# Two transformer blocks with four attention branches and gated feed-forward layers

A Trainium2 kernel in Tile, and a series of changes to it. Each change is traced through the code, then its result is given.

The kernel takes 512 tokens of width 1024 through two transformer blocks with gated feed-forward layers, differential and MLA attention in the first, and Fox and top-128 sparse attention in the second. Most operands are split into `hi` and `lo` parts, and `mm3` issues three TensorE matmuls per product into one PSUM tile, which ScalarE and VectorE evacuate. Many projections, the index scores and attention are Python generators that `weave` can interleave; `pe` advances a modelled clock and runs the callbacks that `later` has put on `agenda`. Tiles share slots by tag, and a slot passes on when the accessors of its earlier tile are done. The order in which the code emits reads and writes of a tile gives the dependencies that order the engines.

## The inputs

The reference program's inputs, by name, type and shape:

~~~text
x: float32 [1, 512, 1024]
positions: int32 [1, 512]
norm_mix_g: float32 [1, 1024]
w_in: float32 [1, 1024, 4256]
b_gate: float32 [1, 2048]
mla_q_norm_g: float32 [1, 384]
mla_w_uq: float32 [1, 384, 768]
mla_kv_norm_g: float32 [1, 256]
mla_w_ukv: float32 [1, 256, 1024]
diff_lambda_q1: float32 [1, 64]
diff_lambda_k1: float32 [1, 64]
diff_lambda_q2: float32 [1, 64]
diff_lambda_k2: float32 [1, 64]
diff_subln_g: float32 [1, 128]
w_branch_mla: float32 [1, 512, 1024]
w_branch_diff: float32 [1, 512, 1024]
w_out: float32 [1, 1024, 1024]
norm_ffn_g: float32 [1, 1024]
w_ffn_gate: float32 [1, 1024, 2816]
w_ffn_up: float32 [1, 1024, 2816]
w_ffn_down: float32 [1, 2816, 1024]
norm_final_g: float32 [1024]
c_2: float32 [1, 1024]
positions_2: int32 [1, 512]
ada_w_2: float32 [1, 1024, 9216]
ada_b_2: float32 [1, 9216]
norm_g_2: float32 [1, 3, 1024]
ffn1_w1_2: float32 [1, 1024, 2816]
ffn1_w3_2: float32 [1, 1024, 2816]
ffn1_w2_2: float32 [1, 2816, 1024]
w_in_2: float32 [1, 1024, 4528]
fox_f_bias_2: float32 [1, 8]
fox_qk_g_2: float32 [1, 2, 64]
dsa_qk_g_2: float32 [1, 2, 64]
w_br_fox_2: float32 [1, 512, 1024]
w_br_dsa_2: float32 [1, 512, 1024]
w_out_2: float32 [1, 1024, 1024]
ffn2_w1_2: float32 [1, 1024, 2816]
ffn2_w3_2: float32 [1, 1024, 2816]
ffn2_w2_2: float32 [1, 2816, 1024]
~~~

## The kernel

This version passes the check below. Parts that the changes do not touch are left out, as marked.

~~~python
import logging
import math
from contextlib import ExitStack
import numpy as np
import concourse.bass as bass
import concourse.tile as tile
from concourse import mybir
from concourse._compat import with_exitstack
F32 = mybir.dt.float32
F32R = mybir.dt.float32r
I32 = mybir.dt.int32
AF = mybir.ActivationFunctionType
OP = mybir.AluOpType
AX = mybir.AxisListType
P = 128
S = 512
NT = S // P
D = 1024
KD = D // P
FF = 2816
KF = FF // P
EPS = 1e-6
BIG = 1.0e30
CHUNK = 64
TOPK = 128
WST, WHL = 3, 3
HEAD, TAIL = 3, 3
LAT1, LAT2 = 1600.0, 3900.0
_VROWS = [("b_gate", 16), ("mla_q_norm_g", 3), ("mla_kv_norm_g", 2),
          ("diff_subln_g", 1), ("norm_ffn_g", 8), ("norm_final_g", 8), ("norm_g_2", 24), ("c_2", 8)]
_VOFF = {}
# ... lines 32 to 35 left out
_VFOX = _o
_VN = _o + 2
# ... lines 38 to 43 left out
C_TRI, C_CAU, C_CHK, C_ONE, C_FR = 0, 128, 640, 768, 896
C_FOX = C_FR + NF1 + NF2
C_SEL = C_FOX + 18
C_N = C_SEL + P
# ... lines 48 to 66 left out
def tile_two_blocks(ctx: ExitStack, tc: tile.TileContext, A: dict, out: bass.AP, dbg=None, stop=None):
    nc = tc.nc
    PE, ACT, DVE, POOL, SP = nc.tensor, nc.scalar, nc.vector, nc.gpsimd, nc.sync
    PSUM = bass.MemoryType.PSUM
    dbg = dbg or {}
    def bc(ap, shape):
        return ap.to_broadcast(shape)
    def flat(name):
        ap = A[name]
        n = 1
        for s in ap.shape:
            n *= s
        return ap.tensor, ap.offset, n
    def rows(name, n0=0, n=None):
        t, o, tot = flat(name)
        n = tot // P if n is None else n
        return bass.AP(tensor=t, offset=o + n0 * P, ap=[[P, n], [1, P]])
    def bcast_rows(name, off, n):
        t, o, _ = flat(name)
        return bass.AP(tensor=t, offset=o + off, ap=[[0, P], [1, n]])
    def dump(name, ap):
        if name in dbg:
            SP.dma_start(dbg[name], ap)
    def mark(n):
        if "marks" in dbg:
            dbg["marks"].append((n, int(nc.get_next_instruction_name().split("-")[1])))
    const = ctx.enter_context(tc.tile_pool(name="const", bufs=1))
    xp = ctx.enter_context(tc.tile_pool(name="xp", bufs=1))
    hp = ctx.enter_context(tc.tile_pool(name="hp", bufs=1))
    wp = ctx.enter_context(tc.tile_pool(name="wp", bufs=1))
    tp = ctx.enter_context(tc.tile_pool(name="tp", bufs=1))
    pp = ctx.enter_context(tc.tile_pool(name="pp", bufs=1, space=PSUM))
    def psd():
        return pp.tile([P, 512], F32, name="psd", tag="d", bufs=4)
    def pst():
        return pp.tile([P, 512], F32, name="pst", tag="tr", bufs=1)
    def pss():
        return pp.tile([P, 512], F32, name="pss", tag="s", bufs=2)
    def pso():
        return pp.tile([P, 512], F32, name="pso", tag="o", bufs=1)
    HALVES = ((0, 256), (256, 512))
    WHOLE = ((0, 512),)
# ... lines 109 to 112 left out
    agenda = []
    def pe(ns):
        clock[0] += ns
        while agenda and agenda[0][0] <= clock[0]:
            agenda.pop(0)[1]()
    def later(ns, f):
        agenda.append((clock[0] + ns, f))
        agenda.sort(key=lambda a: a[0])
    def flush():
        while agenda:
            agenda.pop(0)[1]()
    p0 = ExitStack()
    pre = p0.enter_context(tc.tile_pool(name="pre", bufs=1))
    ident = const.tile([P, P], F32, name="ident")
    SP.dma_start(ident, A["ident"])
    vm = pre.tile([8, P], F32, name="vm")
    ACT.dma_start(vm, rows("norm_mix_g"))
    xN = pre.tile([P, NT, D], F32, name="xN")
# ... lines 131 to 133 left out
    CC = const.tile([P, C_N], F32, name="CC")
    POOL.dma_start(CC, A["consts"])
    dsag = const.tile([P, 2, 64], F32, name="dsag")
    POOL.dma_start(dsag.rearrange("p a b -> p (a b)"), bcast_rows("dsa_qk_g_2", 0, 128))
    foxb = const.tile([P, 8], F32, name="foxb")
# ... lines 139 to 141 left out
    chk = CC[:, C_CHK:C_CHK + P]
    def causal(t):
        return CC[:, C_CAU + 384 - P * t:C_CAU + 512]
    def parts(pool, n, tag, rows_=P, cols_=S):
        return [(pool.tile([rows_, cols_], F32R, name=f"{tag}h{k}", tag=f"{tag}h{k}"),
                 pool.tile([rows_, cols_], F32R, name=f"{tag}l{k}", tag=f"{tag}l{k}")) for k in range(n)]
    mark("setup")
    gm = const.tile([P, 8], F32, name="gm")
# ... lines 150 to 167 left out
    def rsqrt_of(v, n):
        nt_ = tp.tile([P, 3, n], F32, name="nt_", tag=f"nt{n}", bufs=2)
# ... lines 170 to 178 left out
    def rstd_of(ssum, n, width):
        v = tp.tile([P, n], F32, name="v_", tag=f"v{n}", bufs=2)
        DVE.tensor_scalar(v, ssum, 1.0 / width, EPS, op0=OP.mult, op1=OP.add)
        return rsqrt_of(v, n)
    def load_w(W, r0, nk, c0, ncol, eng=None):
        st = wp.tile([P, 1024], F32, name="wst", tag="wst", bufs=WST)
# ... lines 185 to 190 left out
        hi = wp.tile([P, 1024], F32R, name="whi", tag="whi", bufs=WHL)
        lo = wp.tile([P, 1024], F32R, name="wlo", tag="wlo", bufs=WHL)
# ... lines 193 to 196 left out
    def split(kt, m):
        r, k0 = [], 0
        while k0 < kt:
            n = min(m, kt - k0)
            r.append((k0, n))
            k0 += n
        return r
    def col_pieces(W, kt, c0, eng=None):
        n = -(-kt // 8)
        per = -(-kt // n)
        r = []
        for k0, n_ in split(kt, per):
            hi, lo = load_w(W, k0 * P, n_, c0, P, eng)
            r += [(hi[:, k], lo[:, k]) for k in range(n_)]
        return r
    def mm3(ps, a, b, first, last):
        PE.matmul(ps, a[0], b[0], start=first, stop=False)
        PE.matmul(ps, a[0], b[1], start=False, stop=False)
        PE.matmul(ps, a[1], b[0], start=False, stop=last)
    def sl(a, s):
        return a[0][:, s], a[1][:, s]
    def gemm_T(items, acts, kt):
        for W, c0, ev in items:
            ws = col_pieces(W, kt, c0)
            ps = psd()
            for k in range(kt):
                mm3(ps, ws[k], acts[k], k == 0, k == kt - 1)
                if k == kt - 1:
                    ev(ps, 0, S)
                pe(648)
                yield 648
    def gemm_T_halves(items, acts, kt, after=None, k_outer=False):
        ws = [col_pieces(W, kt, c0, POOL if k_outer else None) for W, c0, _ in items]
        for a, b in HALVES:
            s = slice(a, b)
            if k_outer and a == 0:
                pss_ = [psd() for _ in items]
                for k in range(kt):
                    for i in range(len(items)):
                        mm3(pss_[i][:, :b - a], ws[i][k], sl(acts[k], s), k == 0, k == kt - 1)
                        pe(327)
                for i, (_, _, ev) in enumerate(items):
                    ev(pss_[i][:, :b - a], a, b)
            else:
                for i, (_, _, ev) in enumerate(items):
                    ps = psd()
                    for k in range(kt):
                        mm3(ps[:, :b - a], ws[i][k], sl(acts[k], s), k == 0, k == kt - 1)
                        pe(327)
                    ev(ps[:, :b - a], a, b)
            if after:
                after(a, b)
    def gemm_N(*a):
        run(gemm_Ng(*a))
    def gemm_Ng(W, c0, ncol, acts, kt, evac):
        pq = [psd() for _ in range(NT)]
        for k0, nk in split(kt, 1024 // ncol):
            hi, lo = load_w(W, k0 * P, nk, c0, ncol)
            for t in range(NT):
                for k in range(nk):
                    mm3(pq[t][:, :ncol], sl(acts[k0 + k], slice(t * P, (t + 1) * P)), (hi[:, k], lo[:, k]),
                        k0 + k == 0, k0 + k == kt - 1)
                    if k0 + k == kt - 1:
                        evac(pq[t][:, :ncol], t)
                    ns = 3 * max(107.0, ncol / 2.4)
                    pe(ns)
                    yield ns
    def run(g):
        for _ in g:
            pass
    def weave(main, fill):
        debt = 0.0
        for want in main:
            debt += want
            while debt > 0:
                n = next(fill, None)
                if n is None:
                    break
                debt -= n
        run(fill)
    def chain(*gs):
        for g in gs:
            if callable(g):
                g()
            else:
                yield from g
    def bcast_tok(r, cols):
        ps = pss()
        for i, c in enumerate(cols):
            PE.transpose(ps[:, i * P:(i + 1) * P], r[:, c:c + 1].to_broadcast([P, P]), ident)
        return ps
    class Stat:
        def __init__(self, name):
            self.acc = tp.tile([P, S], F32, name="acc" + name, tag="acc" + name, bufs=1)
            self.seen = set()
        def add(self, x, a, b, scale=1.0):
            for a, b, o in ([(a, b, 0)] if b - a <= 256 else [(a, a + 256, 0), (a + 256, b, 256)]):
                xx = x[:, o:o + b - a]
                if a not in self.seen:
                    ACT.activation(self.acc[:, a:b], xx, AF.Square, scale=scale)
                    self.seen.add(a)
                else:
                    sq = tp.tile([P, b - a], F32, name="sq", tag="sq", bufs=2)
                    ACT.activation(sq, xx, AF.Square, scale=scale)
                    DVE.tensor_tensor(self.acc[:, a:b], self.acc[:, a:b], sq, op=OP.add)
        def sums(self, a, b, ps, c0):
            for i in range((b - a) // P):
                s = a + i * P
                PE.matmul(ps[:, c0 + i:c0 + i + 1], self.acc[:, s:s + P], ones[:, 0:1],
                          start=True, stop=True)
    def norm_half(x, R, a, b, g, sh, acts):
        for k in range(KD):
            xn = tp.tile([P, b - a], F32, name="xn", tag="xn", bufs=2)
            hi, lo = acts[k]
            DVE.scalar_tensor_tensor(xn, x[k][:, a:b], g(k), R, op0=OP.mult, op1=OP.mult)
            if sh is None:
                ACT.activation(hi[:, a:b], xn, AF.Copy)
                DVE.tensor_tensor(lo[:, a:b], xn, hi[:, a:b].bitcast(F32), op=OP.subtract)
            else:
                ACT.activation(hi[:, a:b], xn, AF.Identity, bias=sh(k))
                DVE.scalar_tensor_tensor(lo[:, a:b], xn, sh(k), hi[:, a:b].bitcast(F32),
                                         op0=OP.add, op1=OP.subtract)
    def norm_T(x, stat, g, sh):
        acts = parts(hp, KD, "h")
        def half(a, b):
            def first():
                pv = pst()
                stat.sums(a, b, pv, 0)
                r = rstd_of(pv[:, 0:2], 2, D)
                later(LAT2, lambda: second(r))
            def second(r):
                R = bcast_tok(r, (0, 1))
                norm_half(x, R[:, :b - a], a, b, g, sh, acts)
            later(LAT1, first)
        return acts, half
    def apply_rope(ap, x, H, o, half, tab):
# ... lines 333 to 337 left out
        tt = [ap.tile([P, 512], F32, name="rp", tag="sc", bufs=3)[:, :n].rearrange(
# ... lines 339 to 344 left out
        DVE.tensor_tensor(x2, x2, tt[2], op=OP.add)
    def turn(src, rows_, hi, lo, scale=None, bank=psd):
        ps = bank()
        for t in range(NT):
            PE.transpose(ps[:rows_, t * P:(t + 1) * P], src(t), ident)
        if scale is None:
            ACT.activation(hi, ps[:rows_], AF.Copy)
            DVE.tensor_tensor(lo, ps[:rows_], hi.bitcast(F32), op=OP.subtract)
        else:
            ACT.activation(hi, ps[:rows_], AF.Copy, scale=scale)
            DVE.scalar_tensor_tensor(lo, ps[:rows_], scale, hi.bitcast(F32), op0=OP.mult, op1=OP.subtract)
    def head_parts(pool, src, rows_, nm, scale=None, bank=psd):
        hi = pool.tile([P, S], F32R, name=nm + "h", tag=nm + "h", bufs=2)
        lo = pool.tile([P, S], F32R, name=nm + "l", tag=nm + "l", bufs=2)
        turn(src, rows_, hi[:rows_], lo[:rows_], scale, bank)
        return hi, lo
    def attention(ap, maps, fill):
        n = len(maps) * NT
        qk, st, ex_late, exs = {}, {}, [], {}
        def prep(m):
            if m < len(maps):
                p = maps[m]["prep"]
                qk[m] = p() if p else qk[m - 1]
                if maps[m]["extra"]:
                    ex_late.append((m, maps[m]["extra"]))
        def scores(i):
            m, t = divmod(i, NT)
            M = maps[m]
            q, k = qk[m]
            w = P * (t + 1)
            qs = slice(t * P, (t + 1) * P)
            st[i] = [one_map(M, m, t, q, k, w, qs, *r) for r in zip(M["rows"], M["sums"])]
            if "pair" in M:
                M["pair"](t, *(sc[:, :w] for sc in st[i]))
            st[i] = st[i][0]
        def one_map(M, m, t, q, k, w, qs, rows, sums):
            r0, r1 = rows
            ps = pss()
            PE.matmul(ps[:, :w], q[0][r0:r1, qs], k[0][r0:r1, :w], start=True, stop=False)
# ... lines 384 to 389 left out
            if ex is not None:
                PE.matmul(ps[:, :w], ex[0][:, qs], ex[1][:, :w], start=False, stop=True)
            pe(3 * max(107.0, w / 2.4))
            sc = ap.tile([P, S], F32, name="sc", tag="sc", bufs=3)
            mn = ap.tile([P, 1], F32, name="mn", tag="mn", bufs=4)
            DVE.tensor_tensor_reduce(sc[:, :w], ps[:, :w], M["mask"](t), scale=1.0, scalar=3.0e38,
                                     op0=OP.add, op1=OP.min, accum_out=mn)
            ACT.activation(sc[:, :w], sc[:, :w], AF.Exp, bias=mn, scale=-1.0,
                           accum_out=sums[:, t:t + 1])
            return sc
        def turned(i):
            t = i % NT
            w = P * (t + 1)
            pt = pst()
            for j in range(t + 1):
                PE.transpose(pt[:, j * P:(j + 1) * P], st[i][:, j * P:(j + 1) * P], ident)
            pe(107.0 * (t + 1))
            pT = ap.tile([P, S], F32, name="pT", tag="pT", bufs=2)
            (ACT.copy if t % 2 else DVE.tensor_copy)(pT[:, :w], pt[:, :w])
            st[i] = pT
        po = {}
        def values(i):
            m, t = divmod(i, NT)
            M = maps[m]
            if t == 0:
                po[m] = pso()
            pT = st.pop(i)
            for j in range(t + 1):
                PE.matmul(M["po"](po[m], t), pT[:, j * P:(j + 1) * P], M["V"](j), start=j == 0, stop=j == t)
            pe(213.0 * (t + 1))
            if t == NT - 1:
                M["done"](po.pop(m))
        prep(0)
        for i in range(n + 2):
            if i < n:
                scores(i)
            yield fill * 0.5
            if 0 <= i - 1 < n:
                turned(i - 1)
            if i % NT == 1 and i < n:
                prep(i // NT + 1)
            yield fill * 0.25
            if 0 <= i - 2 < n:
                values(i - 2)
            yield fill * 0.25
    MOD = const.tile([P, 72], F32, name="MOD")
    ada = A["ada_w_2"][0]
    ada_state = {"i": 0}
    def ada_group(fp):
# ... lines 439 to 442 left out
        acc = fp.tile([P, 512], F32, name="ada", tag="ada", bufs=2)
        for q in range(4):
            st = wp.tile([P, 1024], F32, name="wst", tag="wst", bufs=WST)
            v = st.rearrange("p (k c) -> p k c", k=2)
            SP.dma_start(v, ada[q * 256:q * 256 + 256, i * 512:i * 512 + 512].rearrange("(k p) c -> p k c", p=P))
            for k in range(2):
                kc = cond[:, 2 * q + k:2 * q + k + 1]
                if q + k == 0:
                    DVE.tensor_scalar(acc, v[:, k], kc, None, op0=OP.mult)
                else:
                    DVE.scalar_tensor_tensor(acc, v[:, k], kc, acc, op0=OP.mult, op1=OP.add)
        v = fp.tile([P, 512], F32, name="ada", tag="ada", bufs=2)
        DVE.transpose(v, acc)
        g = i % 6
        if g == 0:
            ada_state["sums"] = fp.tile([P, 96], F32, name="ada_red", tag="ada_red", bufs=2)
        ada_red = ada_state["sums"]
        DVE.tensor_reduce(ada_red[:, 16 * g:16 * g + 16], v.rearrange("p (c j) -> p c j", j=32), axis=AX.X, op=OP.add)
        def columns():
# ... lines 462 to 470 left out
        if g == 5:
            later(9000, columns)
    def ffn(x, acts, w1, w3, w2, gate, stat_add, after, tick=None):
        with tc.tile_pool(name="ffn", bufs=1, reuse_waits="tile") as fp:
            hid = parts(fp, KF, "f")
            sil = {}
            def ev_gate(m):
                def ev(ps, a, b):
                    if a == 0:
                        sil[m] = fp.tile([P, S], F32, name="sil", tag="sil", bufs=2)
                    ACT.activation(sil[m][:, a:b], ps, AF.Silu)
                return ev
            def ev_up(m):
                def ev(ps, a, b):
                    hf = fp.tile([P, b - a], F32, name="hf", tag="hf", bufs=2)
                    DVE.tensor_tensor(hf, ps, sil[m][:, a:b], op=OP.mult)
                    hi, lo = hid[m]
                    ACT.activation(hi[:, a:b], hf, AF.Copy)
                    DVE.tensor_tensor(lo[:, a:b], hf, hi[:, a:b].bitcast(F32), op=OP.subtract)
                return ev
# ... lines 491 to 498 left out
            def ev_down(m):
                def ev(ps, a, b):
                    if gate is None:
                        DVE.tensor_tensor(x[m][:, a:b], ps, x[m][:, a:b], op=OP.add)
                    else:
                        DVE.scalar_tensor_tensor(x[m][:, a:b], ps, gate(m), x[m][:, a:b],
                                                 op0=OP.mult, op1=OP.add)
                    stat_add(m, a, b)
                return ev
# ... lines 508 to 510 left out
    s0 = const.tile([P, NT], F32, name="s0")
    for t in range(NT):
        sqj = pre.tile([P, D], F32, name="sqj", tag="sqj", bufs=1)
        ACT.activation(sqj, xN[:, t], AF.Square, accum_out=s0[:, t:t + 1])
    r0 = const.tile([P, NT], F32, name="r0")
    DVE.tensor_copy(r0, rstd_of(s0, NT, D))
    def sumsq_heads(x, H, dim, pool, n=NT):
        ss = tp.tile([P, n * H], F32, name="ss", tag=f"ss{n * H}", bufs=2)
        per = min(n, max(1, 512 // (H * dim)))
        for t in range(0, n, per):
            sq = pool.tile([P, 512], F32, name="sqh", tag="pT", bufs=2)
            v = sq[:, :per * H * dim].rearrange("p (t h d) -> p t h d", t=per, h=H)
            ACT.activation(v, x[:, t:t + per], AF.Square)
            DVE.tensor_reduce(ss[:, t * H:(t + per) * H].rearrange("p (t h) -> p t h", t=per), v,
                              axis=AX.X, op=OP.add)
        return ss
    def gate_items(W, c0, dst, bias, R=None):
        def mk(m):
            def ev(ps, a, b):
                d = dst(m)[:, a:b]
                if R is not None:
                    DVE.tensor_tensor(d, ps, R[:, a:b], op=OP.mult)
                    ACT.activation(d, d, AF.Tanh, scale=0.5, bias=bias(m))
                else:
                    ACT.activation(d, ps, AF.Tanh, scale=0.5)
            return ev
        return [(W, c0 + m * P, mk(m)) for m in range(KD)]
    def merge_first(t2):
        def mk(m):
            def ev(ps, a, b):
                d = t2[m][:, a:b]
                DVE.scalar_tensor_tensor(d, d, 1.0, ps, op0=OP.add, op1=OP.mult)
            return ev
        return mk
    nB = 10
    def merge(ap, t1, t2, mg):
        def mk(m):
            def ev(ps, a, b):
                sm = ap.tile([P, S], F32, name="sm", tag="sc", bufs=3)
                DVE.scalar_tensor_tensor(sm, t1[m], 1.0, ps, op0=OP.add, op1=OP.mult)
                DVE.tensor_tensor(sm, sm, t2[m], op=OP.add)
                hi = ap.tile([P, S], F32R, name="mgh", tag="T2", bufs=8)
                lo = ap.tile([P, S], F32R, name="mgl", tag="B", bufs=nB)
                ACT.activation(hi, sm, AF.Copy)
                DVE.tensor_tensor(lo, sm, hi.bitcast(F32), op=OP.subtract)
                mg.append((hi, lo))
# ... lines 557 to 560 left out
    with tc.tile_pool(name="a1", bufs=1, reuse_waits="tile") as ap:
        sums = ap.tile([P, 64], F32, name="sums")
        rs = ap.tile([P, 64], F32, name="rs")
        v1 = ap.tile([P, P], F32, name="v1", tag="T2", bufs=8)
        v2 = ap.tile([P, P], F32, name="v2", tag="T2", bufs=8)
# ... lines 566 to 573 left out
        pi = ap.tile([8, P], I32, name="pi", tag="T2", bufs=8)
        POOL.dma_start(pi[0:4, :], rows("positions"))
        POOL.dma_start(pi[4:8, :], rows("positions_2"))
        lamv = ap.tile([P, 4, 64], F32, name="lamv", tag="T2", bufs=8)
# ... lines 578 to 580 left out
        PJ = ap.tile([P, NT, 1568], F32, name="PJ", tag="PJ")
        def ev_pj(g):
            def ev(ps, t):
                ACT.activation(PJ[:, t, 392 * g:392 * g + 392], ps, AF.Copy, scale=r0[:, t:t + 1])
            return ev
        gemm_N(w_in, o1, 392, h, KD, ev_pj(0))
        mark("tables")
        VC = const.tile([P, 128 + 72 + 8], F32, name="VC")
# ... lines 589 to 591 left out
        pf = ap.tile([8, P], F32, name="pf", tag="T2", bufs=8)
# ... lines 593 to 597 left out
        def col(name, k=0):
            o = _VOFF[name] + k
            return VC[:, o:o + 1]
        derived = const.tile([P, 32], F32, name="derived")
# ... lines 602 to 611 left out
        NFA = NF1 + NF2
        rope = const.tile([P, 2, NT, NFA], F32, name="rope")
        ang = ap.tile([P, NT, NFA], F32, name="ang", tag="T2", bufs=8)
# ... lines 615 to 617 left out
        kk = ap.tile([P, NT, NFA], F32, name="kk", tag="T2", bufs=8)
        MAGIC = 12582912.0
# ... lines 620 to 631 left out
        def table(o, half):
            return rope[:, 0, :, o:o + half], rope[:, 1, :, o:o + half]
        lam4 = const.tile([P, 4], F32, name="lam4")
        lj = ap.tile([P, 64], F32, name="lj", tag="T2", bufs=8)
# ... lines 636 to 645 left out
        R0 = ap.tile([P, S], F32, name="R0")
        ACT.copy(R0, bcast_tok(r0, range(NT)))
        mark("ropediff")
        krN = ap.tile([P, NT, 1, 32], F32, name="krN")
# ... lines 650 to 657 left out
        B = lambda nm: ap.tile([P, S], F32R, name=nm, tag="B", bufs=nB)
        t2 = [ap.tile([P, S], F32, name=f"t2_{m}", tag="T2", bufs=8) for m in range(KD)]
        oTd = [(xp.tile([P, S], F32R, name=f"odh{k}", tag=f"x{2 * k}"),
                xp.tile([P, S], F32R, name=f"odl{k}", tag=f"x{2 * k + 1}")) for k in range(4)]
        def mk_diff(hh):
            s0_, s1_ = (sums[:, 8 * hh + 4 * i:8 * hh + 4 * i + 4] for i in range(2))
            r0_, r1_ = (rs[:, 8 * hh + 4 * i:8 * hh + 4 * i + 4] for i in range(2))
            def prep():
                q = head_parts(ap, lambda t: dqN[:, t, 2 * hh:2 * hh + 2].rearrange("p h d -> p (h d)"), P, "q", -0.125)
                k = head_parts(ap, lambda t: dkN[:, t, 2 * hh:2 * hh + 2].rearrange("p h d -> p (h d)"), P, "k")
                return q, k
            def pair(t, p0, p1):
                c = slice(t, t + 1)
                DVE.reciprocal(r1_[:, c], s1_[:, c])
                DVE.scalar_tensor_tensor(r1_[:, c], r1_[:, c], nlam, s0_[:, c], op0=OP.mult, op1=OP.mult)
                DVE.scalar_tensor_tensor(p0, p1, r1_[:, c], p0, op0=OP.mult, op1=OP.add)
            def done(po):
                DVE.reciprocal(r0_, s0_)
                o = ap.tile([P, NT, P], F32, name="odN", tag="oN", bufs=2)
                DVE.tensor_tensor(o, po.rearrange("p (t d) -> p t d", t=NT), r0_[:, :, None].to_broadcast([P, NT, P]),
                                  op=OP.mult)
                rd = rstd_of(sumsq_heads(o[:, :, None, :], 1, P, ap), NT, P)
                DVE.tensor_tensor(o, o, rd[:, :, None].to_broadcast([P, NT, P]), op=OP.mult)
                later(7000, lambda: turn(lambda t: o[:, t], P, oTd[hh][0], oTd[hh][1], g08))
            return dict(prep=prep, rows=[(0, 64), (64, 128)], mask=causal,
                        V=lambda j: dvN[:, j, hh], po=lambda p, t: p[:, t * P:(t + 1) * P],
# ... lines 684 to 688 left out
        def lat_items(c0, n, dst, g, stat):
            def mk(m):
                def ev(ps, a, b):
                    hi, lo = dst[m]
                    stat.add(ps, 0, S)
                    ACT.activation(hi, ps, AF.Copy, scale=col(g, m))
                    DVE.scalar_tensor_tensor(lo, ps, col(g, m), hi.bitcast(F32), op0=OP.mult, op1=OP.subtract)
                return ev
            return [(w_in, c0 + m * P, mk(m)) for m in range(n)]
# ... lines 698 to 706 left out
        vl = ap.tile([P, 8], F32, name="vl")
        r02 = ap.tile([P, 8], F32, name="r02")
# ... lines 709 to 714 left out
        rl = ap.tile([P, 8], F32, name="rl")
# ... lines 716 to 719 left out
        mqk = ap.tile([P, NT, 1536], F32, name="mqk", tag="PJ")
        mqN = mqk[:, :, 0:768].rearrange("p t (h d) -> p t h d", h=8)
        mkN = mqk[:, :, 768:1536].rearrange("p t (h d) -> p t h d", h=8)
        mvN = ap.tile([P, NT, 8, 64], F32, name="mvN")
# ... lines 724 to 727 left out
        def ev_kv(hf):
            def ev(ps, t):
                v = ps.rearrange("p (h d) -> p h d", h=4)
                s = rl[:, 4 + t:5 + t]
                ACT.activation(mkN[:, t, 4 * hf:4 * hf + 4, 0:64], v[:, :, 0:64], AF.Copy, scale=s)
                ACT.activation(mvN[:, t, 4 * hf:4 * hf + 4, :], v[:, :, 64:128], AF.Copy, scale=s)
            return ev
# ... lines 735 to 741 left out
        def t1_of(m):
            while len(t1) <= m:
                t1.append(ap.tile([P, S], F32, name="t1", tag="B", bufs=nB))
            return t1[m]
        oTm = {}
        def pair_done(hh, c, on, oT_at):
            def done(po):
                r = rs[:, c:c + 4]
                DVE.reciprocal(r, sums[:, c:c + 4])
                if hh % 2 == 0:
                    on[hh // 2] = ap.tile([P, NT, 2, 64], F32, name="oN", tag="oN", bufs=2)
                o = on[hh // 2]
                DVE.tensor_tensor(o[:, :, hh % 2], po[:, :256].rearrange("p (t d) -> p t d", t=NT),
                                  r[:, :, None].to_broadcast([P, NT, 64]), op=OP.mult)
                if hh % 2:
                    hi, lo = oT_at(hh // 2)
                    later(2500, lambda: turn(lambda t: o[:, t].rearrange("p h d -> p (h d)"), P, hi, lo))
            return done
        on = {}
        oTm = [(xp.tile([P, S], F32R, name=f"omh{k}", tag=f"x{2 * k}"),
                xp.tile([P, S], F32R, name=f"oml{k}", tag=f"x{2 * k + 1}")) for k in range(4)]
        def mk_mla(hh):
            c = 32 + hh * 4
            def prep():
                q = head_parts(ap, lambda t: mqN[:, t, hh], 96, "q")
                k = head_parts(ap, lambda t: mkN[:, t, hh], 96, "k")
                return q, k
            return dict(prep=prep, rows=[(0, 96)], mask=causal, V=lambda j: mvN[:, j, hh],
                        po=lambda p, t: p[:, t * 64:t * 64 + 64], sums=[sums[:, c:c + 4]], extra=None,
                        done=pair_done(hh, c, on, lambda k: oTm[k]))
# ... lines 772 to 782 left out
        x = [xp.tile([P, S], F32, name=f"x{k}", tag=f"x{k}") for k in range(KD)]
        mark("out1")
        st = Stat("a")
        def ev_out1(m):
            def ev(ps, a, b):
                DVE.scalar_tensor_tensor(x[m][:, a:b], ps, 0.5, x[m][:, a:b], op0=OP.mult, op1=OP.add)
                st.add(x[m][:, a:b], a, b)
            return ev
        its = [(A["w_out"][0], m * P, ev_out1(m)) for m in range(KD)]
        def xT(k):
            xr = ap.tile([P, NT, P], F32, name="xr", tag="pT", bufs=2)
            SP.dma_start(xr, xsrc[:, :, k * P:(k + 1) * P])
            def f():
                ps = pss()
                for t in range(NT):
                    PE.transpose(ps[:, t * P:(t + 1) * P], xr[:, t], ident)
                ACT.copy(x[k], ps)
            return f
# ... lines 801 to 807 left out
    def both(m, a, b):
        st1.add(x[m][:, a:b], a, b)
        st2.add(x[m][:, a:b], a, b, scale=col("norm_final_g", m))
    GS = const.tile([P, 24], F32, name="GS")
    G5 = const.tile([P, 24], F32, name="G5")
    def gs(s):
        return lambda k: GS[:, 8 * s + k:8 * s + k + 1]
    def shf(s):
        return lambda k: MOD[:, 24 * s + k:24 * s + k + 1]
    def mods(s):
        o = _VOFF["norm_g_2"] + 8 * s
        DVE.scalar_tensor_tensor(GS[:, 8 * s:8 * s + 8], MOD[:, 24 * s + 8:24 * s + 16], 1.0, VC[:, o:o + 8],
                                 op0=OP.add, op1=OP.mult)
        DVE.tensor_scalar(G5[:, 8 * s:8 * s + 8], MOD[:, 24 * s + 16:24 * s + 24], 0.5, None, op0=OP.mult)
    GF = const.tile([P, 8], F32, name="GF")
    def half_final(a, b):
# ... lines 824 to 826 left out
        def first():
            pv = pst()
            st1.sums(a, b, pv, 0)
            st2.sums(a, b, pv, 2)
            v = tp.tile([P, 4], F32, name="vf", tag="vf", bufs=2)
            q = tp.tile([P, 2], F32, name="qf", tag="qf", bufs=2)
# ... lines 833 to 837 left out
            DVE.tensor_tensor(q, y[:, 0:2], y[:, 2:4], op=OP.mult)
            later(LAT2 + 700, lambda: second(y, q))
        def second(y, q):
            R2 = bcast_tok(q, (0, 1))
            R1 = bcast_tok(y, (0, 1))
            norm_half(x, R2[:, :b - a], a, b, lambda k: GF[:, k:k + 1], shf(0), half_final.h)
            for k in range(KD):
                DVE.scalar_tensor_tensor(x[k][:, a:b], x[k][:, a:b], col("norm_final_g", k), R1[:, :b - a],
                                         op0=OP.mult, op1=OP.mult)
        later(LAT1, first)
    def tick(every, last):
        def f(i, fp):
            if i % every == 0 and ada_state["i"] < last:
                ada_group(fp)
        return f
    ffn(x, h, A["w_ffn_gate"][0], A["w_ffn_up"][0], A["w_ffn_down"][0], None, both, half_final, tick(6, 6))
    h = half_final.h
    mark("ffn2")
    def one_stat(st):
        return lambda m, a, b: st.add(x[m][:, a:b], a, b)
    st = Stat("a")
    nxt = {}
    def half_mix(a, b):
        if a == 0:
            nxt["h"], nxt["f"] = norm_T(x, st, gs(1), shf(1))
        nxt["f"](a, b)
    ffn(x, h, A["ffn1_w1_2"][0], A["ffn1_w3_2"][0], A["ffn1_w2_2"][0],
        lambda m: G5[:, m:m + 1], one_stat(st), half_mix, tick(3, 18))
    h = nxt["h"]
    nB = 8
    with tc.tile_pool(name="a2", bufs=1, reuse_waits="tile") as ap:
        sums = ap.tile([P, 64], F32, name="sums")
        rs = ap.tile([P, 64], F32, name="rs")
        t2 = [ap.tile([P, S], F32, name=f"t2_{m}", tag="T2", bufs=8) for m in range(KD)]
        gate_a = gate_items(w_in2, 2480, lambda m: t2[m], None)
        gemm_T_halves(gate_a[:HEAD], h, KD, k_outer=True)
        flush()
        mark("small")
        smN = ap.tile([P, NT, 432], F32, name="smN")
        gemm_N(w_in2, ((1536, 8), (2056, 424)), 432, h, KD, lambda ps, t: ACT.copy(smN[:, t], ps))
        mark("logsig")
        ffb = ap.tile([P, NT, 8], F32, name="ffb")
        DVE.tensor_tensor(ffb, smN[:, :, 0:8], foxb[:, None, :].to_broadcast([P, NT, 8]), op=OP.add)
        lg = [ap.tile([P, 32], F32, name=f"lg{i}") for i in range(4)]
# ... lines 882 to 900 left out
        DVE.tensor_scalar(iwN, iwN, 8 ** -0.5, None, op0=OP.mult)
        def head_norm(x, H):
            r = rstd_of(sumsq_heads(x, H, 64, ap), NT * H, 64)
            DVE.tensor_tensor(x, x, r.rearrange("p (t h) -> p t h", t=NT)[:, :, :, None].to_broadcast(
                [P, NT, H, 64]), op=OP.mult)
        mark("projfox")
        fqN = ap.tile([P, NT, 8, 64], F32, name="fqN", tag="A0")
        fkN = ap.tile([P, NT, 8, 64], F32, name="fkN", tag="A1")
        fvN = ap.tile([P, NT, 8, 64], F32, name="fvN", tag="A2")
        gemm_N(w_in2, 0, 512, h, KD, lambda ps, t: ACT.copy(fqN[:, t].rearrange("p h d -> p (h d)"), ps))
        head_norm(fqN, 8)
        Fs = ap.tile([P, NT, 32], F32, name="Fs")
        Fr = ap.tile([P, NT, 8], F32R, name="Fr")
        Ff = ap.tile([P, NT, 8], F32, name="Ff")
        FT = ap.tile([32, S], F32, name="FT")
        FM = ap.tile([32, S], F32R, name="FM")
        fc = CC[:32, C_FOX:C_FOX + 18]
        def fsum():
            psF = pso()
            for t in range(NT):
                for u in range(t + 1):
                    PE.matmul(psF[:, 8 * t:8 * t + 8], tri if u == t else ones, lg[2][:, 8 * u:8 * u + 8],
                              start=u == 0, stop=u == t)
            DVE.tensor_copy(Ff, psF[:, :32].rearrange("p (t h) -> p t h", t=NT))
            ACT.activation(Fr, Ff, AF.Copy)
            for i in (0, 2):
                DVE.tensor_copy(Fs[:, :, 8 * i:8 * i + 8], Fr.bitcast(F32))
                DVE.tensor_tensor(Fs[:, :, 8 * i + 8:8 * i + 16], Ff, Fr.bitcast(F32), op=OP.subtract)
            later(4000, frows)
        def frows():
            psx = pso()
            for t in range(NT):
                PE.transpose(psx[:32, t * P:(t + 1) * P], Fs[:, t], ident)
            ACT.copy(FT, psx[:32])
            DVE.tensor_scalar(FM, FT, fc[:, 16:17], fc[:, 17:18], op0=OP.mult, op1=OP.add)
        iq, ik = [], []
        ik4 = ap.tile([P, NT, 4, 32], F32, name="ik4", tag="pT", bufs=2)
        DVE.tensor_copy(ik4, ikN.to_broadcast([P, NT, 4, 32]))
        def turn_iq(k):
            iq.append(head_parts(ap, lambda t: iqN[:, t, 4 * k:4 * k + 4].rearrange("p h d -> p (h d)"), P, "q",
                                 bank=pst))
        def turn_ik():
            ik.extend(head_parts(ap, lambda t: ik4[:, t].rearrange("p h d -> p (h d)"), P, "k", bank=pst))
        later(1000, lambda: turn_iq(0))
        later(4000, lambda: turn_iq(1))
        later(7000, turn_ik)
        later(10000, fsum)
        gemm_N(w_in2, 512, 512, h, KD, lambda ps, t: ACT.copy(fkN[:, t].rearrange("p h d -> p (h d)"), ps))
        head_norm(fkN, 8)
        mark("index")
        bias = [chk] + [ap.tile([P, P * (t + 1)], F32, name=f"wk{t}") for t in range(1, NT)]
        def index():
            for t in range(1, NT):
                w = P * (t + 1)
                qs = slice(t * P, (t + 1) * P)
                wk = bias[t]
                for hh in range(8):
                    rr = slice(32 * (hh % 4), 32 * (hh % 4) + 32)
                    tpos = (32 * (hh % 4), 0)
                    ah, al = iq[hh // 4]
                    ps = pss()
                    PE.matmul(ps[:, :w], ah[rr, qs], ik[0][rr, :w], start=True, stop=False, tile_position=tpos)
                    PE.matmul(ps[:, :w], ah[rr, qs], ik[1][rr, :w], start=False, stop=False, tile_position=tpos)
                    PE.matmul(ps[:, :w], al[rr, qs], ik[0][rr, :w], start=False, stop=True, tile_position=tpos)
                    rl_ = ap.tile([P, S], F32, name="rl_", tag="sc", bufs=3)
                    ACT.activation(rl_[:, :w], ps[:, :w], AF.Relu, scale=32 ** -0.5)
                    if hh == 0:
                        DVE.tensor_scalar(wk, rl_[:, :w], iwN[:, t, 0:1], None, op0=OP.mult)
                    else:
                        DVE.scalar_tensor_tensor(wk, rl_[:, :w], iwN[:, t, hh:hh + 1], wk, op0=OP.mult, op1=OP.add)
                    yield 850
                DVE.tensor_tensor(wk[:, w - P:], wk[:, w - P:], chk, op=OP.subtract)
        weave(index(), gemm_Ng(w_in2, 1024, 512, h, KD,
                               lambda ps, t: ACT.copy(fvN[:, t].rearrange("p h d -> p (h d)"), ps)))
        def keep_round(t, r):
            wk = bias[t]
            m8 = ap.tile([P, 8], F32, name="m8", tag="m8", bufs=2)
            DVE.max(out=m8, in_=wk)
            DVE.match_replace(out=wk, in_to_replace=m8, in_values=wk, imm_value=-3.0e38)
            if r == TOPK // 8 - 1:
                w = P * (t + 1)
                DVE.tensor_scalar(wk, wk, -2.0e38, BIG, op0=OP.is_gt, op1=OP.mult)
                DVE.tensor_tensor(wk[:, w - P:], wk[:, w - P:], chk, op=OP.add)
        rounds = [(t, r) for t in range(1, NT) for r in range(TOPK // 8)]
        mark("attfox")
        on = {}
        B = lambda nm: ap.tile([P, S], F32R, name=nm, tag="B", bufs=nB)
        oTf = [(B("ofh"), B("ofl")) for _ in range(4)]
        def mk_fox(hh):
            def prep():
                g = hh // 2
                q = head_parts(ap, lambda t: fqN[:, t, 2 * g:2 * g + 2].rearrange("p h d -> p (h d)"), P, "q", foxgq)
                k = head_parts(ap, lambda t: fkN[:, t, 2 * g:2 * g + 2].rearrange("p h d -> p (h d)"), P, "k", foxgk)
                return q, k
            def extra():
                fs = ap.tile([32, S], F32R, name="fs", tag="fs", bufs=1)
                DVE.tensor_scalar(fs, FT, fc[:, hh:hh + 1], fc[:, 8 + hh:9 + hh], op0=OP.mult, op1=OP.add)
                return fs, FM
            i = hh % 2
            return dict(prep=prep if i == 0 else None, rows=[(64 * i, 64 * i + 64)], mask=causal,
                        V=lambda j: fvN[:, j, hh], po=lambda p, t: p[:, t * 64:t * 64 + 64],
                        sums=[sums[:, 4 * hh:4 * hh + 4]], extra=extra,
                        done=pair_done(hh, 4 * hh, on, lambda k: oTf[k]))
        filler = chain(gemm_T(gate_a[HEAD:], h, KD))
        weave(attention(ap, [mk_fox(hh) for hh in range(8)], 25.5e3 / 34), filler)
        for t, r in rounds:
            keep_round(t, r)
        mark("projdsa")
        dqN = ap.tile([P, NT, 8, 64], F32, name="dq2N", tag="A0")
        gemm_N(w_in2, 1544, 512, h, KD, lambda ps, t: ACT.copy(dqN[:, t].rearrange("p h d -> p (h d)"), ps))
        head_norm(dkN, 1)
        for t in range(NT):
            DVE.tensor_tensor(dkN[:, t], dkN[:, t], dsag[:, 1:2, :], op=OP.mult)
        apply_rope(ap, dkN, 1, 0, 8, table(NF1, 8))
        head_norm(dqN, 8)
        for t in range(NT):
            DVE.tensor_tensor(dqN[:, t], dqN[:, t], dsag[:, 0:1, :].to_broadcast([P, 8, 64]), op=OP.mult)
        apply_rope(ap, dqN, 8, 0, 8, table(NF1, 8))
        dk2 = ap.tile([P, NT, 2, 64], F32, name="dk2", tag="pT", bufs=2)
        DVE.tensor_copy(dk2, dkN.to_broadcast([P, NT, 2, 64]))
        mark("brfox")
        m2 = merge_first(t2)
        run(gemm_T([(A["w_br_fox_2"][0], m * P, m2(m)) for m in range(KD)], oTf, 4))
        kk_ = head_parts(ap, lambda t: dk2[:, t].rearrange("p h d -> p (h d)"), P, "k")
        mark("attdsa")
        t1 = []
        on = {}
        oTs = [ap.tile([P, 4, S], F32R, name=f"oTs{i}", tag=f"A{i + 1}") for i in range(2)]
        def mk_dsa(hh):
            def prep():
                g = hh // 2
                return head_parts(ap, lambda t: dqN[:, t, 2 * g:2 * g + 2].rearrange("p h d -> p (h d)"), P, "q",
                                  -0.125), kk_
            i = hh % 2
            c = 32 + 4 * hh
            return dict(prep=prep if i == 0 else None, rows=[(64 * i, 64 * i + 64)], mask=lambda t: bias[t],
                        V=lambda j: dvN[:, j], po=lambda p, t: p[:, t * 64:t * 64 + 64],
                        sums=[sums[:, c:c + 4]], extra=None,
                        done=pair_done(hh, c, on, lambda k: (oTs[0][:, k], oTs[1][:, k])))
        filler = chain(gemm_T(gate_items(w_in2, 3504, t1_of, None), h, KD))
        weave(attention(ap, [mk_dsa(hh) for hh in range(8)], 33.0e3 / 34), filler)
        mark("brdsa")
        mg = []
        m1 = merge(ap, t1, t2, mg)
        run(gemm_T([(A["w_br_dsa_2"][0], m * P, m1(m)) for m in range(KD)],
                   [(oTs[0][:, k], oTs[1][:, k]) for k in range(4)], 4))
        mark("out2")
        st = Stat("a")
        def ev_out2(m):
            def ev(ps, a, b):
                DVE.scalar_tensor_tensor(x[m][:, a:b], ps, G5[:, 8 + m:9 + m], x[m][:, a:b], op0=OP.mult, op1=OP.add)
                st.add(x[m][:, a:b], a, b)
            return ev
# ... lines 1054 to 1056 left out
        gemm_T_halves(its[-TAIL:], mg, KD, half)
    mark("ffn3")
    outv = out[0].rearrange("(t p) d -> p t d", p=P)
    def finish(m, a, b):
        later(1500, lambda: finish_(m, a, b))
    def finish_(m, a, b):
        ps = pst()
        ot = tp.tile([P, S], F32, name="ot", tag="accb", bufs=1)
        n = (b - a) // P
        for i in range(n):
            PE.transpose(ps[:, i * P:(i + 1) * P], x[m][:, a + i * P:a + (i + 1) * P], ident)
        ACT.copy(ot[:, :b - a], ps[:, :b - a])
        SP.dma_start(outv[:, a // P:b // P, m * P:(m + 1) * P], ot[:, :b - a].rearrange("p (t d) -> p t d", t=n))
    ffn(x, h, A["ffn2_w1_2"][0], A["ffn2_w3_2"][0], A["ffn2_w2_2"][0], lambda m: G5[:, 16 + m:17 + m], finish, None)
    flush()
_OUT = ((1, S, D), "float32")
def kernel(**inputs):
# ... lines 1074 to 1077 left out
    try:
# ... lines 1079 to 1083 left out
        for name, a in feeds.items():
            arrays[f"in_{name}_dram"] = a
            aps[name] = nc.dram_tensor(f"in_{name}_dram", a.shape, mybir.dt.from_np(a.dtype),
                                       kind="ExternalInput").ap()
        o = nc.dram_tensor("out_0_dram", _OUT[0], mybir.dt.from_np(np.dtype(_OUT[1])), kind="ExternalOutput").ap()
# ... lines 1089 to 1095 left out
~~~

## The check

Each version is built for the chip and then run in the instruction-level simulator with its race detector on. The run must end, and the outputs must be finite and agree with the reference within bounds. A version can fail by a data race (a PSUM bank conflict among them), a semaphore race, a deadlock, NaN or inf, wrong values, a read of memory that it has not written, or a refusal by the build. The simulator fills memory that was never written with NaN and refuses most reads of bytes that still belong to an earlier tile. Tile gives a tile its slot at its first write; tiles of one tag take their slots in the order in which the code first writes them, while other ready work may be reordered; a deadlock over slots is found when the kernel is built.

## Change 1, to the kernel above

~~~diff
--- before.py
+++ after.py
@@ -358,6 +358,12 @@
         lo = pool.tile([P, S], F32R, name=nm + "l", tag=nm + "l", bufs=2)
         turn(src, rows_, hi[:rows_], lo[:rows_], scale, bank)
         return hi, lo
+    def early(M, ns):
+        f = M["prep"]
+        def g():
+            qk = f(pst)
+            M["prep"] = lambda: qk
+        later(ns, g)
     def attention(ap, maps, fill):
         n = len(maps) * NT
         qk, st, ex_late, exs = {}, {}, [], {}
@@ -945,11 +951,10 @@
         later(4000, lambda: turn_iq(1))
         later(7000, turn_ik)
         later(10000, fsum)
-        gemm_N(w_in2, 512, 512, h, KD, lambda ps, t: ACT.copy(fkN[:, t].rearrange("p h d -> p (h d)"), ps))
-        head_norm(fkN, 8)
         mark("index")
         bias = [chk] + [ap.tile([P, P * (t + 1)], F32, name=f"wk{t}") for t in range(1, NT)]
         def index():
+            yield 12000
             for t in range(1, NT):
                 w = P * (t + 1)
                 qs = slice(t * P, (t + 1) * P)
@@ -970,8 +975,34 @@
                         DVE.scalar_tensor_tensor(wk, rl_[:, :w], iwN[:, t, hh:hh + 1], wk, op0=OP.mult, op1=OP.add)
                     yield 850
                 DVE.tensor_tensor(wk[:, w - P:], wk[:, w - P:], chk, op=OP.subtract)
-        weave(index(), gemm_Ng(w_in2, 1024, 512, h, KD,
-                               lambda ps, t: ACT.copy(fvN[:, t].rearrange("p h d -> p (h d)"), ps)))
+        on = {}
+        B = lambda nm: ap.tile([P, S], F32R, name=nm, tag="B", bufs=nB)
+        oTf = [(B("ofh"), B("ofl")) for _ in range(4)]
+        def mk_fox(hh):
+            def prep(bank=psd):
+                g = hh // 2
+                q = head_parts(ap, lambda t: fqN[:, t, 2 * g:2 * g + 2].rearrange("p h d -> p (h d)"), P, "q", foxgq,
+                               bank)
+                k = head_parts(ap, lambda t: fkN[:, t, 2 * g:2 * g + 2].rearrange("p h d -> p (h d)"), P, "k", foxgk,
+                               bank)
+                return q, k
+            def extra():
+                fs = ap.tile([32, S], F32R, name="fs", tag="fs", bufs=1)
+                DVE.tensor_scalar(fs, FT, fc[:, hh:hh + 1], fc[:, 8 + hh:9 + hh], op0=OP.mult, op1=OP.add)
+                return fs, FM
+            i = hh % 2
+            return dict(prep=prep if i == 0 else None, rows=[(64 * i, 64 * i + 64)], mask=causal,
+                        V=lambda j: fvN[:, j, hh], po=lambda p, t: p[:, t * 64:t * 64 + 64],
+                        sums=[sums[:, 4 * hh:4 * hh + 4]], extra=extra,
+                        done=pair_done(hh, 4 * hh, on, lambda k: oTf[k]))
+        maps = [mk_fox(hh) for hh in range(8)]
+        def after_fk():
+            head_norm(fkN, 8)
+        weave(index(), chain(
+            gemm_Ng(w_in2, 512, 512, h, KD, lambda ps, t: ACT.copy(fkN[:, t].rearrange("p h d -> p (h d)"), ps)),
+            after_fk, lambda: early(maps[0], 14000),
+            gemm_Ng(w_in2, 1024, 512, h, KD, lambda ps, t: ACT.copy(fvN[:, t].rearrange("p h d -> p (h d)"), ps))))
+        flush()
         def keep_round(t, r):
             wk = bias[t]
             m8 = ap.tile([P, 8], F32, name="m8", tag="m8", bufs=2)
@@ -983,26 +1014,11 @@
                 DVE.tensor_tensor(wk[:, w - P:], wk[:, w - P:], chk, op=OP.add)
         rounds = [(t, r) for t in range(1, NT) for r in range(TOPK // 8)]
         mark("attfox")
-        on = {}
-        B = lambda nm: ap.tile([P, S], F32R, name=nm, tag="B", bufs=nB)
-        oTf = [(B("ofh"), B("ofl")) for _ in range(4)]
-        def mk_fox(hh):
-            def prep():
-                g = hh // 2
-                q = head_parts(ap, lambda t: fqN[:, t, 2 * g:2 * g + 2].rearrange("p h d -> p (h d)"), P, "q", foxgq)
-                k = head_parts(ap, lambda t: fkN[:, t, 2 * g:2 * g + 2].rearrange("p h d -> p (h d)"), P, "k", foxgk)
-                return q, k
-            def extra():
-                fs = ap.tile([32, S], F32R, name="fs", tag="fs", bufs=1)
-                DVE.tensor_scalar(fs, FT, fc[:, hh:hh + 1], fc[:, 8 + hh:9 + hh], op0=OP.mult, op1=OP.add)
-                return fs, FM
-            i = hh % 2
-            return dict(prep=prep if i == 0 else None, rows=[(64 * i, 64 * i + 64)], mask=causal,
-                        V=lambda j: fvN[:, j, hh], po=lambda p, t: p[:, t * 64:t * 64 + 64],
-                        sums=[sums[:, 4 * hh:4 * hh + 4]], extra=extra,
-                        done=pair_done(hh, 4 * hh, on, lambda k: oTf[k]))
+        mark("attfox2")
         filler = chain(gemm_T(gate_a[HEAD:], h, KD))
-        weave(attention(ap, [mk_fox(hh) for hh in range(8)], 25.5e3 / 34), filler)
+        for _ in range(4):
+            next(filler)
+        weave(attention(ap, maps, 23.0e3 / 34), filler)
         for t, r in rounds:
             keep_round(t, r)
         mark("projdsa")
~~~

The change interleaves the `fkN` projection with `index()` behind an initial `yield 12000`, schedules the first Fox map's `prep` early through `early` on the `pst` bank, and starts attention with four `filler` steps. Two things are to be checked: whether `iq` and `ik` are filled before `index()` reads them, and whether the early `q` tiles get slots without waiting on later `index()` matmuls that read `iq`.

`later` sets `turn_iq(0)`, `turn_iq(1)`, `turn_ik` and `fsum` 1000, 4000, 7000 and 10000 ns ahead. At 512 columns a `gemm_Ng` step advances the clock by `3 * max(107.0, ncol / 2.4)`, 640 ns, and a projection has 32 steps. For `yield 12000`, `weave` draws 19 steps, 12160 ns, before resuming `index()`. The callbacks run in steps 2, 7, 11 and 16, so `iq` and `ik` are complete at the first read.

The two `iq` pairs hold both slots of tags `qh` and `ql`. `index()` yields 850 another 24 times, and its last matmuls are emitted after filler step 50. `early` is called after step 32, at 20480 ns, and falls due at 34480 ns, which step 54 reaches. Every reader of `iq` is then ahead of the new `q` writes, and `ik` leaves one `k` slot free.

`pst` has its own tag, so the four `psd` tiles of the open `fvN` projection are not needed. The four `next(filler)` calls advance one gate product that `weave` finishes.

Verdict: it passes the check.

Result: the version passed the check.

## Change 2, on top of change 1

~~~diff
--- before.py
+++ after.py
@@ -951,10 +951,11 @@
         later(4000, lambda: turn_iq(1))
         later(7000, turn_ik)
         later(10000, fsum)
+        gemm_N(w_in2, 512, 512, h, KD, lambda ps, t: ACT.copy(fkN[:, t].rearrange("p h d -> p (h d)"), ps))
+        head_norm(fkN, 8)
         mark("index")
         bias = [chk] + [ap.tile([P, P * (t + 1)], F32, name=f"wk{t}") for t in range(1, NT)]
         def index():
-            yield 12000
             for t in range(1, NT):
                 w = P * (t + 1)
                 qs = slice(t * P, (t + 1) * P)
@@ -975,6 +976,17 @@
                         DVE.scalar_tensor_tensor(wk, rl_[:, :w], iwN[:, t, hh:hh + 1], wk, op0=OP.mult, op1=OP.add)
                     yield 850
                 DVE.tensor_tensor(wk[:, w - P:], wk[:, w - P:], chk, op=OP.subtract)
+        def keep_round(t, r):
+            wk = bias[t]
+            m8 = ap.tile([P, 8], F32, name="m8", tag="m8", bufs=2)
+            DVE.max(out=m8, in_=wk)
+            DVE.match_replace(out=wk, in_to_replace=m8, in_values=wk, imm_value=-3.0e38)
+            if r == TOPK // 8 - 1:
+                w = P * (t + 1)
+                DVE.tensor_scalar(wk, wk, -2.0e38, BIG, op0=OP.is_gt, op1=OP.mult)
+                DVE.tensor_tensor(wk[:, w - P:], wk[:, w - P:], chk, op=OP.add)
+        rounds = [(t, r) for t in range(1, NT) for r in range(TOPK // 8)]
+        mark("attfox")
         on = {}
         B = lambda nm: ap.tile([P, S], F32R, name=nm, tag="B", bufs=nB)
         oTf = [(B("ofh"), B("ofl")) for _ in range(4)]
~~~

The change projects and normalises `fkN` before `index()` while the woven chain still does so again, drops `yield 12000`, and adds an earlier copy of `keep_round`, `rounds` and a mark. Two things are to be checked: whether `fkN` holds singly normalised keys when the Fox `prep` reads it, and whether `early` still fires only after the last `index()` matmul that reads `iq`.

`gemm_N(w_in2, 512, 512, ...)` writes `fkN` and `head_norm(fkN, 8)` scales it in place. The chain's first `gemm_Ng` then starts fresh PSUM sums, and its `ACT.copy` overwrites all four `fkN[:, t]`. These copies hit the same tile, so they are ordered behind the first normalisation. `after_fk` normalises the fresh values, and the Fox `prep` is emitted after it. The keys it reads are normalised once.

The new projection takes 32 steps of 640 ns, 20480 ns, which covers the callbacks due at 1000 to 10000 ns; `iq` and `ik` are full before `index()` starts. `index()` now yields 850 24 times, 20400 in all. `weave` pays with exactly 32 filler steps, the whole repeated projection. The 33rd `next` comes from `run(fill)`, when `index()` has ended, and only it reaches `after_fk` and `early`. The callback fires 22 steps into the `fvN` projection, behind every matmul that reads `iq`.

The first `keep_round` and `rounds` are rebound to equal definitions before use.

Verdict: it passes the check.

Result: the version passed the check.

## Change 3, on top of change 1

~~~diff
--- before.py
+++ after.py
@@ -1014,11 +1014,26 @@
                 DVE.tensor_tensor(wk[:, w - P:], wk[:, w - P:], chk, op=OP.add)
         rounds = [(t, r) for t in range(1, NT) for r in range(TOPK // 8)]
         mark("attfox")
-        mark("attfox2")
+        on = {}
+        B = lambda nm: ap.tile([P, S], F32R, name=nm, tag="B", bufs=nB)
+        oTf = [(B("ofh"), B("ofl")) for _ in range(4)]
+        def mk_fox(hh):
+            def prep():
+                g = hh // 2
+                q = head_parts(ap, lambda t: fqN[:, t, 2 * g:2 * g + 2].rearrange("p h d -> p (h d)"), P, "q", foxgq)
+                k = head_parts(ap, lambda t: fkN[:, t, 2 * g:2 * g + 2].rearrange("p h d -> p (h d)"), P, "k", foxgk)
+                return q, k
+            def extra():
+                fs = ap.tile([32, S], F32R, name="fs", tag="fs", bufs=1)
+                DVE.tensor_scalar(fs, FT, fc[:, hh:hh + 1], fc[:, 8 + hh:9 + hh], op0=OP.mult, op1=OP.add)
+                return fs, FM
+            i = hh % 2
+            return dict(prep=prep if i == 0 else None, rows=[(64 * i, 64 * i + 64)], mask=causal,
+                        V=lambda j: fvN[:, j, hh], po=lambda p, t: p[:, t * 64:t * 64 + 64],
+                        sums=[sums[:, 4 * hh:4 * hh + 4]], extra=extra,
+                        done=pair_done(hh, 4 * hh, on, lambda k: oTf[k]))
         filler = chain(gemm_T(gate_a[HEAD:], h, KD))
-        for _ in range(4):
-            next(filler)
-        weave(attention(ap, maps, 23.0e3 / 34), filler)
+        weave(attention(ap, [mk_fox(hh) for hh in range(8)], 25.5e3 / 34), filler)
         for t, r in rounds:
             keep_round(t, r)
         mark("projdsa")
~~~

The change rebuilds `on`, `oTf` and `mk_fox` after the weave and runs attention on fresh maps without the four `filler` steps, leaving the earlier `maps` and its early `prep` in place. Two things are to be checked: whether the unread early `q` and `k` tiles free their slots for the new `head_parts`, and whether the first `oTf` tiles hold no slots of tag `B`.

Tags `qh`, `ql`, `kh` and `kl` have `bufs=2`. In code order the `q` tiles are `iq[0]`, `iq[1]`, the early pair and the new map 0's pair; the `k` tiles are `ik`, the early pair and the new pair. The last `index()` matmul is emitted after filler step 50, and the early callback fires at step 54. The early `hi` has two accessors, the ScalarE write and the VectorE read that forms `lo`; `lo` has only the VectorE write. Neither needs anything from attention, so the early slots come back without a later reader, and the new `head_parts` can take theirs.

The first `oTf` names eight tiles of tag `B`, which has `bufs=nB`, 8. A slot goes to a tile at its first write. The only writer of those tiles is `turn`, set up by `pair_done` and reached through `M["done"]` in `attention`; the old `maps` are never passed there. All eight slots are left to the second `oTf`.

`weave` still ends with `run(fill)`, so the gate projections in `filler` complete without the four separate steps.

Verdict: it passes the check.

Result: the version passed the check.

## Change 4, to the kernel above

~~~diff
--- before.py
+++ after.py
@@ -950,6 +950,7 @@
         mark("index")
         bias = [chk] + [ap.tile([P, P * (t + 1)], F32, name=f"wk{t}") for t in range(1, NT)]
         def index():
+            yield 12000
             for t in range(1, NT):
                 w = P * (t + 1)
                 qs = slice(t * P, (t + 1) * P)
~~~

The change makes `index()` yield 12000 before its first matmul, so that `weave` runs more of the `fvN` projection ahead of the index scores. Two things are to be checked: whether `weave` completes both `index()` and the `fvN` projection when the filler runs out first, and whether the callbacks on `agenda` that fill `iq` and `ik` run before `index()` reads them.

The `fvN` projection has four weight loads, four token tiles and two `k` steps per load, 32 steps of 640 ns. `weave` answers `yield 12000` with 19 of them, which leaves a debt of -160. Nine yields of 850 draw 12 more and the tenth draws the last, leaving a debt of 20. The following `next(fill, None)` runs the generator to its end and returns `None`, and `break` leaves only the inner `while`. The outer `for` still resumes `index()` for its remaining 14 scores and the last two `DVE.tensor_tensor` subtractions, for `t` of 2 and 3. Both generators finish: all four `fvN[:, t]` copies and all 24 scores are emitted before `weave` returns.

`turn_iq(0)`, `turn_iq(1)` and `turn_ik` are due 1000, 4000 and 7000 ns after they are set. The `fkN` projection, run by `gemm_N` before `index()` is defined, advances the clock by 20480 ns. `pe` runs the three in its steps 2, 7 and 11. The first score comes after that, so `iq[hh // 4]`, `ik[0]` and `ik[1]` exist and their writes precede the matmuls that read them.

Verdict: it passes the check.

Result: the version passed the check.
